# A change to a kernel

A Trainium2 kernel in Tile. Each change is traced through the code before it is run; then its result is given, and at the end why.

## The inputs

From the reference program:

~~~python
D_MODEL = 1024
BATCH = 1
SEQ = 256
DEPTH = 2
N_MIXERS = 2
N_POOL_LAYERS = (DEPTH + 1) // 2
N_DN_LAYERS = DEPTH // 2
RMS_EPS = 1e-6
POOL_WINDOWS = (2, 4, 8, 16)
POOL_GROUPS = len(POOL_WINDOWS)
POOL_GROUP_DIM = D_MODEL // POOL_GROUPS
DN_HEAD_DIM = 128
DN_HEADS = D_MODEL // DN_HEAD_DIM
DN_KEY_DIM = DN_HEADS * DN_HEAD_DIM
DN_CONV = 4
DN_CHUNK = 64
DN_IN_DIM = 4 * DN_KEY_DIM + 2 * DN_HEADS
DENSE_FF = 2816
N_EXPERTS = 8
TOP_K = 2
EXPERT_FF = 3584
DEPTH_2 = 1
MEM_LEN = 256
HD = 64
SB_HEADS = 8
FOX_HEADS = 8
MEM_HEADS = 4
MEM_HD = 128
D_SB = SB_HEADS * HD
D_FOX = FOX_HEADS * HD
D_MEM = MEM_HEADS * MEM_HD
N_BRANCH = 3
D_FF = 4 * D_MODEL
BLOCK_Q = 128
EPS = 1e-6
NEG_INF = -1e30
SPLITS = (D_SB, D_SB, D_SB, D_FOX, D_FOX, D_FOX, FOX_HEADS, D_MEM, N_BRANCH * D_MODEL)
D_IN = sum(SPLITS)
_drawn_inputs = setup_inputs
def setup_inputs(seed=0):
    out = dict(first_inputs(seed))
    for name, value in second_inputs(seed + 1).items():
        if name != "x":
            out[name + "_2"] = value
    return out
def setup_inputs(seed=0):
    import zlib
    import numpy as np
    out = dict(_drawn_inputs(seed))
    spreads = {}
    factors = {'g_mix_norm_2': 5.423,
     'g_mem_norm_2': 8.0,
     'g_fox_q_2': 8.0,
     'g_fox_k_2': 8.0,
     'g_mem_q_2': 8.0,
     'g_mem_k_2': 8.0,
     'g_mlp_norm_2': 9.36}
    for name, (base, spread) in spreads.items():
        noise = np.random.default_rng([zlib.crc32(name.encode()), seed]).standard_normal(out[name].shape)
        drawn = base * np.exp(spread * noise) if base else spread * noise
        out[name] = __import__('jax').numpy.asarray(drawn.astype(out[name].dtype))
    for name, factor in factors.items():
        out[name] = (out[name] * factor).astype(out[name].dtype)
    return out
~~~

## The kernel

This version passes the check below. Parts that the changes do not touch are left out, as marked.

~~~python
import math
from contextlib import ExitStack, contextmanager, nullcontext
import numpy as np
import concourse.bass as bass
import concourse.tile as tile
from concourse import mybir
from concourse._compat import with_exitstack
F32 = mybir.dt.float32
F32R = mybir.dt.float32r
BF16 = mybir.dt.bfloat16
I32 = mybir.dt.int32
AF = mybir.ActivationFunctionType
OP = mybir.AluOpType
AX = mybir.AxisListType
PSUM = bass.MemoryType.PSUM
D = 1024
NT = 256
KD = D // 128
FF0 = 2816
FF1 = 4096
NE = 8
FE = 3584
FFC = (1024, 1024, 1024, 512)
# ... lines 24 to 35 left out
def tblk(name, c0, k=KD, w=128):
    return (name, "t", c0, k, w)
def nrow(name, r0, c0, w, k=1):
    return (name, "n", r0, c0, w, k)
# ... lines 40 to 47 left out
def plan_first():
# ... lines 49 to 53 left out
    for c0 in (0, 512):
        u += [nrow("w_mem_kv_2", k, c0, 512, 2) for k in range(0, KD, 2)]
# ... lines 56 to 63 left out
def plan_moe():
    u, last = [], []
    for e in range(NE):
        f0 = 0
        for w in FFC:
# ... lines 69 to 74 left out
def plan_second():
    w = "w_in_2"
    u = [tblk(w, OFF_FL, KD, 8)]
    def nat(c0):
        return [nrow(w, j, c0, 512, 2) for j in range(0, KD, 2)]
# ... lines 80 to 88 left out
    for c0 in (OFF_FQ, OFF_FK, OFF_FV, OFF_MQ):
        u += nat(c0)
# ... lines 91 to 106 left out
def pack_tiles(units, cap, first=()):
    tiles, cur, n = [], [], 0
    for u in units:
        c = unit_cols(u)
        if n + c > (first[len(tiles)] if len(tiles) < len(first) else cap):
# ... lines 112 to 117 left out
def lay_unit(inp, u):
    w = inp[u[0]][0]
    kind = u[1]
    if kind == "t":
        _, _, c0, k, n = u
        return w[:k * 128, c0:c0 + n].reshape(k, 128, n).transpose(1, 0, 2).reshape(128, k * n)
    if kind == "n":
        _, _, r0, c0, n, k = u
        return w[r0 * 128:(r0 + k) * 128, c0:c0 + n].reshape(k, 128, n).transpose(1, 0, 2).reshape(128, k * n)
    if kind == "g":
        return w[u[2]].reshape(2, 128, 256).transpose(1, 0, 2).reshape(128, 512)
    _, _, e, r, c0, n = u
    return w[e, r * 128:(r + 1) * 128, c0:c0 + n]
def lay_stream(inp, units, cap, first=()):
    tiles = pack_tiles(units, cap, first)
    out = np.empty(128 * sum(n for _, n in tiles), np.float32)
# ... lines 134 to 143 left out
def const_cols():
    p = np.arange(128)[:, None]
    f = np.arange(128)[None, :]
    parts = {}
    parts["ident"] = (p == f)
# ... lines 149 to 151 left out
    parts["ones"] = np.ones((128, 128))
    parts["ones2"] = (p // 64 == f // 64)
    parts["negi"] = np.where(p <= f, 0.0, NEG)
    parts["negs"] = np.where(p < f, 0.0, NEG)
    parts["negc"] = np.where(p >= f, 0.0, NEG)
    parts["iota"] = f + 0 * p
    for s in (1, 2, 4, 8, 16, 32, 64):
        parts["lv%d" % s] = ((p // s) == (f // s) + 1) & ((p // (2 * s)) == (f // (2 * s)))
    parts["m1t"] = ((f // 1) == (p // 1) + 1) & ((p // 2) == (f // 2))
    parts["lt8"] = np.broadcast_to((np.arange(8)[None, :] < np.arange(8)[:, None]).reshape(1, 64), (128, 64))
    icnt = np.zeros((128, 8))
    for g, w in enumerate((2, 4, 8, 16)):
        for t in range(2):
            icnt[:, t * 4 + g] = 1.0 / np.minimum(np.arange(t * 128, t * 128 + 128) + 1, w)
    parts["icnt"] = icnt
# ... lines 167 to 174 stand in the diff
    out = np.zeros((128, 4, 2, 256), np.float32)
    for g, w in enumerate((2, 4, 8, 16)):
        cnt = np.minimum(t + 1, w)
        for sc in range(2):
            d = t - (s + sc * 128)
            out[:, g, sc] = ((d >= 0) & (d < w)) * 1.0 - (d == 0) * cnt
    return out.reshape(128, 2048)
def small_cols(inp):
    parts = {}
# ... lines 184 to 187 left out
    parts["fqg"] = np.concatenate([fq, fq]).reshape(128, 1)
    parts["fkg"] = np.concatenate([fk, fk]).reshape(128, 1)
    parts["mqg"] = inp["g_mem_q_2"][0].reshape(128, 1)
    parts["mkg"] = inp["g_mem_k_2"][0].reshape(128, 1)
    parts["rw"] = inp["moe_router_w"][0].reshape(KD, 128, NE).transpose(1, 0, 2).reshape(128, KD * NE)
    for n, a in (("dtb", "dn_dt_bias"), ("alog", "dn_a_log"), ("rb", "moe_router_b"), ("bf", "b_forget_2")):
        parts[n] = np.broadcast_to(inp[a][0].reshape(1, 8), (128, 8))
# ... lines 195 to 197 left out
def lay_inputs(inputs):
    inp = {k: np.asarray(v) for k, v in inputs.items()}
    rows = np.stack([inp["norm_mix_g"][0], inp["norm_ffn_g"][0], inp["norm_mix_g"][1], inp["norm_ffn_g"][1],
# ... lines 201 to 203 left out
    return {
        "x": np.ascontiguousarray(inp["x"][0]),
        "mem": np.ascontiguousarray(inp["mem_2"][0]),
        "rows": np.ascontiguousarray(rows),
        "small": np.ascontiguousarray(np.concatenate([sm[n] for n, _ in SMALL_COLS], axis=1)),
        "cst": np.concatenate([v for v in const_cols().values()], axis=1),
        "band": band_const(),
        "slots": slot_const(),
# ... lines 212 to 216 left out
def cs(c):
    return slice(c * 128, (c + 1) * 128)
class Stream:
    def __init__(self, kb, units, src, cap, first=(), spare=()):
        self.kb, self.src, self.cap = kb, src, cap
        self.raw = None
        self.tiles = pack_tiles(units, cap, first)
# ... lines 224 to 258 left out
    def nxt(self, expect=None):
# ... lines 260 to 265 left out
        with self.kb.held():
            nc.scalar.copy(hi[:, :n], raw)
            eng.tensor_tensor(lo[:, :n], raw, hi[:, :n].bitcast(F32), op=OP.subtract)
        return hi, lo
class KB:
    def __init__(self, ctx, tc, I, out):
        self.ctx, self.tc, self.I, self.out = ctx, tc, I, out
# ... lines 273 to 275 left out
    def pool(self, name, bufs=1, **kw):
        return self.tc.tile_pool(name=name, bufs=bufs, reuse_waits="tile", **kw)
    def setup(self, wsp):
        nc, I = self.nc, self.I
# ... lines 280 to 287 left out
        x = I["x"].rearrange("(c p) d -> p c d", p=128)
# ... lines 289 to 294 left out
        nc.sync.dma_start(ct[:, :128], I["cst"][:, :128])
        self.C = {}
# ... lines 297 to 306 left out
        self.st = Stream(self, plan_first(), I["w_first"], RAW_D)
        self.stm = Stream(self, plan_moe(), I["w_moe"], RAW_M, FIRST_M)
        self.st2 = Stream(self, plan_second(), I["w_second"], RAW_D, spare=SPARE_2)
        def rest():
            nc.sync.dma_start(ct[:, 128:], I["cst"][:, 128:])
            nc.sync.dma_start(st, I["small"])
# ... lines 313 to 317 left out
    def row(self, i):
        g = self.gp.tile([128, D], F32, name="grow", bufs=2)
        r = self.I["rows"]
        self.nc.sync.dma_start(g, bass.AP(tensor=r.tensor, offset=r.offset + i * D, ap=[[0, 128], [1, D]]))
        return g
    def mm3(self, out, l, r, first, last):
        mm = self.nc.tensor.matmul
        mm(out, l[0], r[0], start=first, stop=False)
        mm(out, l[0], r[1], start=False, stop=False)
        mm(out, l[1], r[0], start=False, stop=last)
    def split_ps(self, hi, lo, ps):
        self.last_hi = self.nc.scalar.copy(hi, ps)
# ... lines 330 to 332 left out
    def first(self, ins, others):
# ... lines 334 to 352 left out
    def guess(self, y, x):
        self.nc.vector.tensor_scalar(y.bitcast(I32), x.bitcast(I32), -0.5, float(0x5F3759DF), op0=OP.mult, op1=OP.add)
    def rsqrt(self, x, pool, cols, name="rq"):
        V = self.nc.vector
# ... lines 357 to 365 left out
        V, pool = self.nc.vector, self.sp
# ... lines 367 to 380 left out
    def square(self, x, out, pool=None):
        j = pool.tile([128, 512], F32, name="junk2", bufs=2) if pool else self.gp.tile([128, 512], F32, name="junk")
        self.last_sq = self.nc.scalar.activation(j, x, AF.Square, scale=1.0 / 32, accum_out=out)
# ... lines 384 to 388 left out
        (self.r if r is None else r)[c] = self.rsqrt1(t, "r%d" % c)
    def norm_t(self, h, g, pool, ps, dst=None, name="xn", tname="xT", tag="pt", r=None, tpool=None, prio=1000,
# ... lines 391 to 397 left out
        for c in range(2):
            with self.soon(prio):
                for q in range(2):
                    sl = slice(q * 512, (q + 1) * 512)
                    self.last_xn = nc.vector.scalar_tensor_tensor(xn[:, c, sl], h[:, c, sl], r[c], g[:, sl],
                                                                  op0=OP.mult, op1=OP.mult)
                    if late and c == 0 and q == 1:
                        self.first(self.last_xn, late)
                    p = ps.tile([128, 4, 128], F32, name=tag)
                    for j in range(4):
                        nc.tensor.transpose(p[:, j], xn[:, c, (4 * q + j) * 128:(4 * q + j + 1) * 128], self.C["ident"])
                    if tight and c == 1 and q == 1:
                        self.first(self.last_xn, los)
# ... lines 411 to 420 left out
    def rows_acc(self, ws, xs, acc, first, last):
        for c in range(2):
            for i, (w, x) in enumerate(zip(ws, xs)):
                for n in range(2):
                    self.mm3(acc[c][n], (x[0][:, c * 128:(c + 1) * 128], x[1][:, c * 128:(c + 1) * 128]),
                             (w[0][:, n * 512:(n + 1) * 512], w[1][:, n * 512:(n + 1) * 512]),
                             first and i == 0, last and i == len(ws) - 1)
    def small_n(self, st, xT, name, n, pool, ps, tag="pt"):
# ... lines 429 to 431 left out
        for k in range(KD):
            ks = slice(k * n, (k + 1) * n)
            self.mm3(p[:n], (w[0][:, ks], w[1][:, ks]), (xT[0][:, k], xT[1][:, k]), k == 0, k == KD - 1)
        t = pool.tile([n, NT], F32, name="sm%d" % n)
        nc.scalar.copy(t, p[:n])
        p = ps.tile([128, 2, n], F32, name=tag)
        for c in range(2):
            nc.tensor.transpose(p[:, c], t[:, cs(c)], self.C["ident"][:n, :n])
        return p
    def lin_n(self, st, xT, acc, name, k=KD, group=4):
        for j in range(0, k, group):
            ws = [st.nxt(name) for _ in range(group)]
            xs = [(xT[0][:, j + i], xT[1][:, j + i]) for i in range(group)]
            self.rows_acc(ws, xs, acc, j == 0, j + group == k)
    def acc_tiles(self, ps):
        return [[ps.tile([128, 512], F32, name="acc%d%d" % (c, n)) for n in range(2)] for c in range(2)]
    def add_acc(self, acc):
        self.late = []
        for c in range(2):
            with self.soon(1000):
                for n in range(2):
                    s = self.h[:, c, n * 512:(n + 1) * 512]
                    ins = self.nc.vector.tensor_tensor(s, acc[c][n], s, op=OP.add)
# ... lines 455 to 457 left out
    def pool_layer(self, st):
        nc, tc, I = self.nc, self.tc, self.I
        with self.pool("pl", 1) as pl, self.pool("plps", 4, space=PSUM) as ps, \
                self.pool("placc", 1, space=PSUM) as pa:
            xn, xT = self.norm_t(self.h, self.g0, pl, ps)
            acc = self.acc_tiles(pa)
            self.lin_n(st, xT, acc, "pool_w_in")
            self.rest()
            band = pl.tile([128, 4, 2, NT], F32, name="band")
            nc.sync.dma_start(band, I["band"].rearrange("p (g s t) -> p g s t", g=4, s=2))
            bandr = pl.tile([128, 4, 2, NT], F32R, name="bandr")
            nc.scalar.copy(bandr, band)
            uh = pl.tile([128, 2, D], F32R, name="uh")
            ul = pl.tile([128, 2, D], F32R, name="ul")
            for c in range(2):
                for n in range(2):
                    s = slice(n * 512, (n + 1) * 512)
                    self.split_ps(uh[:, c, s], ul[:, c, s], acc[c][n])
            mh = pl.tile([128, KD, NT], F32R, name="mh", tag="xTh")
            ml = pl.tile([128, KD, NT], F32R, name="ml", tag="xTl")
            for b in range(0, KD, 2):
                p = ps.tile([128, 2, NT], F32, name="pt")
                for r in range(2):
                    ch = slice((b + r) * 128, (b + r + 1) * 128)
# ... lines 482 to 487 left out
            wg = [st.nxt("pool_w_group") for _ in range(4)]
            for c in range(2):
                for q in range(2):
                    p = ps.tile([128, 2, NT], F32, name="pt")
                    for r in range(2):
                        gi = 2 * q + r
                        for k in range(2):
                            self.mm3(p[:, r], (mh[:, 2 * gi + k, c * 128:(c + 1) * 128],
                                               ml[:, 2 * gi + k, c * 128:(c + 1) * 128]),
                                     (wg[gi][0][:, k * 256:(k + 1) * 256], wg[gi][1][:, k * 256:(k + 1) * 256]),
# ... lines 498 to 506 left out
    def ffn(self, st, row, pairs, up, down, gate=None, last=False, at=-1, extra=None):
        nc, tc = self.nc, self.tc
        with self.pool("ff", 1) as pl, self.pool("ffps", 4, space=PSUM) as ps, \
                self.pool("ffacc", 1, space=PSUM) as pa:
# ... lines 511 to 514 left out
            acc = self.acc_tiles(pa)
            prev = None
            def block(name):
                p = ps.tile([128, 2, NT], F32, name="pt")
# ... lines 519 to 521 left out
            for i in range(pairs + 1):
                cur = None
                if i == at:
                    with self.behind():
                        extra(ps)
                if i < pairs:
                    t = pl.tile([128, 2, NT], F32, name="hid", bufs=2)
                    if gate:
                        pg = block(gate)
                        nc.scalar.activation(t, pg, AF.Silu)
                        pu = block(up)
                        nc.vector.tensor_tensor(t, pu, t, op=OP.mult)
                    else:
                        pu = block(up)
# ... lines 536 to 541 left out
                if prev:
                    ws = [st.nxt(down) for _ in range(2)]
                    self.rows_acc(ws, [(prev[0][:, r], prev[1][:, r]) for r in range(2)], acc, i == 1, i == pairs)
                prev = cur
            if not last:
                self.add_acc(acc)
                return
            o = self.out.rearrange("(c p) d -> p c d", p=128)
            for c in range(2):
                for n in range(2):
                    sl = slice(n * 512, (n + 1) * 512)
                    nc.vector.tensor_tensor(self.h[:, c, sl], acc[c][n], self.h[:, c, sl], op=OP.add)
                    (nc.sync, nc.scalar)[n].dma_start(o[:, c, sl], self.h[:, c, sl])
    def deltanet(self, st):
        tc = self.tc
        with self.pool("dn", 1) as pl, self.pool("dnps", 2, space=PSUM) as pa, \
                self.pool("dnpm", 1, space=PSUM) as pm:
# ... lines 559 to 565 left out
    def dn_decay(self, st, xT, pl, pm):
        nc, C = self.nc, self.C
        mm = nc.tensor.matmul
        V = nc.vector
# ... lines 570 to 575 left out
        nc.scalar.activation(e, e, AF.Exp, scale=-1.0)
        V.tensor_scalar(e, e, 1.0, None, op0=OP.add)
# ... lines 578 to 586 left out
        nc.scalar.copy(gc, p)
# ... lines 588 to 594 left out
        V.tensor_tensor(ekd, p, gc, op=OP.subtract)
        nc.scalar.activation(ekd, ekd, AF.Exp)
        return beta, gd, gc, ngc, egc, ekd
    def dn_core(self, st, xT, dec, pl, wk, pa, pm):
        nc, C = self.nc, self.C
        mm = nc.tensor.matmul
        V = nc.vector
        beta, gd, gc, ngc, egc, ekd = dec
        def proj(part, hp):
            ps = pa.tile([128, 2, NT], F32, name="pt")
# ... lines 605 to 607 left out
        def conv(part, hp, y):
            ps = proj(part, hp)
            for r in range(2):
                blk = part * 8 + 2 * hp + r
                cw = C["conv"][:, blk * 4:blk * 4 + 4]
                nc.scalar.activation(y[:, r], ps[:, r], AF.Copy, scale=cw[:, 3:4])
# ... lines 614 to 617 left out
            nc.scalar.activation(y, y, AF.Silu)
        def normed(part, hp, y):
            p = pm.tile([128, 4, 128], F32, name="pn", bufs=2)
            for i, (r, c) in enumerate(CH):
                nc.tensor.transpose(p[:, i], y[:, r, cs(c)], C["ident"])
# ... lines 623 to 632 left out
            for i, (r, c) in enumerate(CH):
                nc.tensor.transpose(p[:, r, cs(c)], n[:, i], C["ident"])
            nc.scalar.copy(y, p)
            if part == 1:
                kd = wk.tile([128, 2, 128], F32, name="kdec", bufs=4)
                for r in range(2):
                    h = 2 * hp + r
                    nc.scalar.activation(kd[:, r], n[:, 2 * r], AF.Copy, scale=ekd[:, 0, h:h + 1])
# ... lines 641 to 665 left out
        for hp in range(4):
# ... lines 667 to 669 left out
            nc.scalar.activation(z, proj(3, hp), AF.Silu)
            outs.append((self.dn_out(hp, prep[hp], vT, wk, pm, beta, egc), z))
        oT = (pl.tile([128, KD, NT], F32R, name="oTh", tag="xTh"), pl.tile([128, KD, NT], F32R, name="oTl", tag="xTl"))
        acc = [[pm.tile([128, 512], F32, name="pn", bufs=2) for n in range(2)],
               [pm.tile([128, 512], F32, name="pm%d" % n) for n in range(2)]]
        for hp in range(4):
            o, z = outs[hp]
            p = pa.tile([128, 4, 128], F32, name="pt")
            for i in range(4):
                nc.tensor.transpose(p[:, i], o[:, i], C["ident"])
# ... lines 680 to 682 left out
            ws = [st.nxt("dn_w_out") for _ in range(2)]
            xs = [(oT[0][:, 2 * hp + i], oT[1][:, 2 * hp + i]) for i in range(2)]
            self.rows_acc(ws, xs, acc, hp == 0, hp == 3)
        self.add_acc(acc)
    def softplus(self, out, x, pool, shape):
        nc, V = self.nc, self.nc.vector
# ... lines 689 to 692 left out
        nc.scalar.activation(e, e, AF.Exp, scale=-1.0)
        V.tensor_scalar(u, e, 1.0, None, op0=OP.add)
        V.tensor_scalar(d, u, -1.0, None, op0=OP.add)
        V.tensor_tensor(d, e, d, op=OP.subtract)
        nc.scalar.activation(e, u, AF.Ln)
        V.reciprocal(u, u)
        V.tensor_tensor(d, d, u, op=OP.mult)
        V.tensor_tensor(e, e, d, op=OP.add)
        V.scalar_tensor_tensor(out, x, 0.0, e, op0=OP.max, op1=OP.add)
    def dn_solve(self, hp, qT, kT, wk, pm, beta, dt):
        nc, C = self.nc, self.C
        mm, V = nc.tensor.matmul, nc.vector
# ... lines 705 to 719 left out
        V.tensor_tensor(QK, p, dt, op=OP.mult)
# ... lines 721 to 723 left out
        V.tensor_tensor(W, b4(C["ident"]), W, op=OP.subtract)
        for s, Q in self.lev.items():
# ... lines 726 to 730 left out
            for i in range(4):
                nc.tensor.transpose(p[:, i], W[:, i], C["ident"])
            nc.scalar.copy(packed(T), even(p))
# ... lines 734 to 741 left out
            r = slice(0, Q.shape[2])
# ... lines 743 to 746 left out
    def dn_out(self, hp, prep, vT, wk, pm, beta, egc):
        nc, C = self.nc, self.C
        mm, V = nc.tensor.matmul, nc.vector
# ... lines 750 to 753 left out
        for i, (r, c) in enumerate(CH):
            nc.tensor.transpose(p[:, i], vT[:, r, cs(c)], C["ident"])
        v = wk.tile([128, 4, 128], F32, name="vnat", bufs=1)
        nc.scalar.copy(v, p)
# ... lines 758 to 761 left out
        for r in range(2):
            h = 2 * hp + r
            nc.scalar.activation(vn[:, 2 * r], p[:, r], AF.Copy, scale=beta[:, 0, h:h + 1])
# ... lines 765 to 767 left out
        S = wk.tile([128, 2, 128], F32, name="state")
        nc.scalar.copy(S, p[:, :2])
# ... lines 770 to 775 left out
        for r in range(2):
            h = 2 * hp + r
            nc.scalar.activation(qs[:, r], p[:, r], AF.Copy, scale=egc[:, 1, h:h + 1])
            nc.scalar.activation(qs[:, 2 + r], p[:, 2 + r], AF.Copy, scale=egc[:, 1, h:h + 1])
# ... lines 780 to 783 left out
        for r in range(2):
            h = 2 * hp + r
            nc.scalar.activation(vn[:, 2 * r + 1], p[:, r], AF.Copy, scale=beta[:, 1, h:h + 1])
# ... lines 787 to 790 left out
        for r in range(2):
            nc.scalar.copy(o[:, 2 * r], p[:, 2 * r])
# ... lines 793 to 801 left out
    def route(self, pl, rp, ps):
        nc, tc, C, V = self.nc, self.tc, self.C, self.nc.vector
        st = self.st
        mm = nc.tensor.matmul
        g = self.row(3)
        trisb = rp.tile([128, 128], BF16, name="trisb")
        onesb = rp.tile([128, 128], BF16, name="onesb")
        nc.gpsimd.tensor_copy(trisb, C["tris"])
        nc.gpsimd.tensor_copy(onesb, C["ones"])
# ... lines 811 to 819 stand in the diff
                sl = slice(q * 512, (q + 1) * 512)
                ins = V.tensor_tensor(hg[:, c, sl], self.h[:, c, sl], g[:, sl], op=OP.mult)
                if c == 0 and q == 1:
                    self.first(ins, self.late + [self.sts[0]])
                p = ps.tile([128, 4, 128], F32, name="pt")
                for j in range(4):
                    nc.tensor.transpose(p[:, j], hg[:, c, (4 * q + j) * 128:(4 * q + j + 1) * 128], C["ident"])
                copied = nc.scalar.copy(hT[:, 4 * q:4 * q + 4, cs(c)], p)
            if c == 0:
                self.first(copied, [self.sqs[1, 0], self.sqs[1, 1]])
# ... lines 830 to 833 left out
            p = ps.tile([128, NE], F32, name="pt")
            for k in range(KD):
                mm(p, hT[:, k, cs(c)], C["rw"][:, k * NE:(k + 1) * NE], start=k == 0, stop=k == KD - 1)
            V.scalar_tensor_tensor(lg[:, c], p, self.r[c], C["rb"], op0=OP.mult, op1=OP.add)
            V.tensor_scalar(self.hn[:, c], hg[:, c], self.r[c], None, op0=OP.mult)
        rank = rp.tile([128, 2, NE], F32, name="rank")
        gt = rp.tile([128, 2, NE, NE], F32, name="gt")
        eq = rp.tile([128, 2, NE, NE], F32, name="eq")
        lb = lg[:, :, None, :].to_broadcast([128, 2, NE, NE])
        l1 = lg[:, :, :, None].to_broadcast([128, 2, NE, NE])
        V.tensor_tensor(gt, lb, l1, op=OP.is_gt)
        V.tensor_tensor(eq, lb, l1, op=OP.is_equal)
        V.tensor_tensor(eq, eq, C["lt8"].rearrange("p (a b) -> p a b", a=NE)[:, None].to_broadcast([128, 2, NE, NE]),
                        op=OP.mult)
        V.tensor_tensor(gt, gt, eq, op=OP.add)
        V.tensor_reduce(rank, gt, axis=AX.X, op=OP.add)
        self.sel = pl.tile([128, 2, NE], F32, name="sel")
        selb = rp.tile([128, 2, NE], BF16, name="selb")
        V.tensor_scalar(selb, rank, 2.0, None, op0=OP.is_lt)
        p = ps.tile([128, 3, NE], F32, name="pt")
# ... lines 854 to 858 left out
        self.pos = pl.tile([128, 3, NE], F32, name="pos")
        V.tensor_copy(self.pos, p)
        V.tensor_scalar(self.sel, rank, 2.0, None, op0=OP.is_lt)
        m = rp.tile([128, 2], F32, name="mx")
        V.tensor_reduce(m, lg, axis=AX.X, op=OP.max)
        V.tensor_tensor(lg, lg, m[:, :, None].to_broadcast([128, 2, NE]), op=OP.subtract)
        nc.scalar.activation(lg, lg, AF.Exp)
        self.gates = pl.tile([128, 2, NE], F32, name="gates")
        self.weigh = lg, pl.tile([128, 2], F32, name="sg")
    def gate(self):
        V = self.nc.vector
        lg, m = self.weigh
        V.tensor_tensor(lg, lg, self.sel, op=OP.mult)
        V.tensor_reduce(m, lg, axis=AX.X, op=OP.add)
        V.reciprocal(m, m)
        V.tensor_tensor(self.gates, lg, m[:, :, None].to_broadcast([128, 2, NE]), op=OP.mult)
    def mem_norm(self, rp, ps):
        nc = self.nc
        mem = rp.tile([128, 2, D], F32, name="mem")
        m = self.I["mem"].rearrange("(c p) d -> p c d", p=128)
# ... lines 879 to 884 left out
    def memory(self, st, pa, pm):
        nc, C = self.nc, self.C
        acc = [pm.tile([128, 512], F32, name="pn", bufs=2) for _ in range(2)]
        self.heads(self.nat512(st, self.mT, "w_mem_kv_2", acc), 4, C["mkg"], self.mk, self.rp, pa)
        acc = [pm.tile([128, 512], F32, name="pm%d" % i) for i in range(2)]
        for c, p in enumerate(self.nat512(st, self.mT, "w_mem_kv_2", acc)):
            nc.scalar.copy(self.mv[:, c], p)
    def gather(self, e, wk, pt):
        nc, C, V = self.nc, self.C, self.nc.vector
        mm = nc.tensor.matmul
        oh = wk.tile([128, 2, 128], F32, name="oh")
        for c in range(2):
            ins = V.tensor_scalar(oh[:, c], C["iota"], self.pos[:, c, e:e + 1], self.sel[:, c, e:e + 1],
# ... lines 898 to 900 left out
                self.gate()
        xg = wk.tile([128, KD, 128], F32, name="xg")
        for q in range(2):
            p = pt.tile([128, 4, 128], F32, name="pt")
            for j in range(4):
                for c in range(2):
                    mm(p[:, j], self.hn[:, c, (4 * q + j) * 128:(4 * q + j + 1) * 128], oh[:, c],
                       start=c == 0, stop=c == 1)
            nc.scalar.copy(xg[:, 4 * q:4 * q + 4], p)
# ... lines 910 to 942 stand in the diff
        st = self.stm
        self.pins[2] = 0
# ... lines 945 to 990 stand in the diff
                main(p, xg, wg, w // 2)
                hid = wk.tile([128, 512], F32, name="hid")
                nc.scalar.activation(hid[:, :w // 2], p[:, :w // 2], AF.Silu)
                wu = [st.plain("moe_w_up") for _ in range(KD)]
# ... lines 995 to 1007 stand in the diff
                    lists[e + 1] = self.gather(e + 1, wk, pt)
            if prev:
                e0, c0, hT, hTx = prev
                if c0 == 0:
                    acc[e0] = pd.tile([128, 512], F32, name="dacc")
                wd = [st.plain("moe_w_down") for _ in range(FFC[c0] // 128)]
                for f, wf in enumerate(wd):
                    s, j = divmod(f, len(wd) // 2)
                    for n in range(2):
                        mm(acc[e0][n * 64:(n + 1) * 64], hT[:, j, s * 64:(s + 1) * 64], wf[:, n * 512:(n + 1) * 512],
                           start=c0 == 0 and f == 0, stop=c0 == len(FFC) - 1 and f == len(wd) - 1)
            if i < len(chunks):
                p = pt.tile([128, 4, 128], F32, name="pt")
                for j in range(w // 256):
# ... lines 1022 to 1051 stand in the diff
                if e0 == 4:
                    self.rare(pg, pt, pd)
            prev = cur
    def block2(self, st):
        nc, V = self.nc, self.nc.vector
        with self.pool("b2", 1) as pl, ExitStack() as first:
            px = first.enter_context(self.pool("b2x", 1))
            with self.pool("b2ps", 3, space=PSUM) as pa, self.pool("b2pm", 1, space=PSUM) as pm:
                xT, finish = self.entry(px, pl, pa)
                lf, nF = self.forget(st, xT, pl, pm)
                q, k, v = self.qkv(pl)
                for b in range(4):
                    p = self.pair_t(st, xT, "w_in_2", pa)
                    nc.scalar.activation(q[:, b], p[:, 0], AF.Copy, scale=0.125)
                    nc.scalar.copy(k[:, b], p[:, 1])
# ... lines 1067 to 1069 left out
                first.close()
# ... lines 1071 to 1075 left out
    def nat(self, st, xT, pa, t):
        acc = [pa.tile([128, 512], F32, name="pt") for _ in range(2)]
        for c, p in enumerate(self.nat512(st, xT, "w_in_2", acc)):
            self.nc.scalar.copy(t[:, c], p)
        return [t[:, c] for c in range(2)]
    def entry(self, px, pl, ps):
        nc, V = self.nc, self.nc.vector
# ... lines 1083 to 1087 left out
        def scale(eng, c, q):
# ... lines 1089 to 1091 left out
        for c in range(2):
            scale(nc.gpsimd, c, 0)
            square(0, c, 0)
        self.first(scale(V, 0, 1), self.late)
        scale(V, 1, 1)
# ... lines 1097 to 1116 left out
        p = pa.tile([128, 2, NT], F32, name="pt")
# ... lines 1118 to 1120 left out
    def nat512(self, st, xT, name, acc):
        for k in range(0, KD, 2):
            w = st.nxt(name)
            for c in range(2):
                cs = slice(c * 128, (c + 1) * 128)
                for r in range(2):
                    self.mm3(acc[c], (xT[0][:, k + r, cs], xT[1][:, k + r, cs]),
                             (w[0][:, r * 512:(r + 1) * 512], w[1][:, r * 512:(r + 1) * 512]),
                             k + r == 0, k + r == KD - 1)
        return acc
    def heads(self, ps2, n, gain, out, wk, ps, tag="pt", bufs=None):
        nc, V = self.nc, self.nc.vector
        w = 512 // n
        for c in range(2):
# ... lines 1135 to 1137 left out
            V.tensor_reduce(s, sq.rearrange("p (h d) -> p h d", h=n), axis=AX.X, op=OP.add)
# ... lines 1139 to 1143 left out
            for j in range(4):
                nc.tensor.transpose(p[:, j], sq[:, j * 128:(j + 1) * 128], self.C["ident"])
            nc.scalar.activation(out[:, :, cs(c)], p, AF.Copy, scale=gain)
    def forget(self, st, xT, pl, pm):
        nc, C, V = self.nc, self.C, self.nc.vector
        mm = nc.tensor.matmul
# ... lines 1150 to 1160 left out
        nc.scalar.copy(nF, p)
        return lf, nF
    def mix(self, st, xT, first, lf, nF, pl, wk, pa, pm):
        nc, C, V = self.nc, self.C, self.nc.vector
# ... lines 1165 to 1182 left out
        q, k, v = first
# ... lines 1184 to 1196 left out
        self.heads(nat(pl.tile([128, 2, 512], F32, name="mqn", tag="v2", bufs=2)), 4, C["mqg"], mq, wk, pm, tag="pr", bufs=2)
# ... lines 1198 to 1204 left out
        acc = [[pm.tile([128, 512], F32, name="pz", bufs=2) for n in range(2)],
               [pm.tile([128, 512], F32, name="pr", bufs=2) for n in range(2)]]
        for g in range(2):
# ... lines 1208 to 1210 left out
            ws = [st.nxt("w_out_2") for _ in range(4)]
            self.rows_acc(ws, [(t[0][:, i], t[1][:, i]) for i in range(4)], acc, g == 0, g == 1)
        self.add_acc(acc)
    def put_o(self, o, hb, po, wk):
        self.split_ps(o[0][:, hb], o[1][:, hb], po)
    def stick(self, hb, q, k, v, o, wk, pm):
        nc, C, V = self.nc, self.C, self.nc.vector
        mm = nc.tensor.matmul
        po = pm.tile([128, NT], F32, name="po")
        for r in range(2):
            ps = slice(r * 64, (r + 1) * 64)
# ... lines 1222 to 1225 left out
            nc.scalar.copy(z, pz)
            e = wk.tile([128, 384], F32, name="sbe", tag="e2")
            nc.scalar.activation(e, z, AF.Abs)
            nc.scalar.activation(e, e, AF.Exp, scale=-1.0)
# ... lines 1230 to 1246 left out
    def fox(self, hb, q, k, v, lf, nF, o, wk, pm):
        nc, C, V = self.nc, self.C, self.nc.vector
        mm = nc.tensor.matmul
        po = pm.tile([128, NT], F32, name="po")
        for r in range(2):
            h = 2 * hb + r
            ps = slice(r * 64, (r + 1) * 64)
# ... lines 1254 to 1262 left out
            nc.scalar.copy(fr[:, 128:256], pf[:, 0:128])
# ... lines 1264 to 1272 left out
            for c, s in enumerate((slice(0, 128), slice(128, 384))):
                V.tensor_reduce(m[:, c:c + 1], z[:, s], axis=AX.X, op=OP.max, negate=True)
                nc.scalar.activation(z[:, s], z[:, s], AF.Exp, bias=m[:, c:c + 1], accum_out=l[:, c:c + 1])
            V.reciprocal(l, l)
            for c, s in enumerate((slice(0, 128), slice(128, 384))):
                V.tensor_scalar(z[:, s], z[:, s], l[:, c:c + 1], None, op0=OP.mult)
            for j in range(3):
                nc.tensor.transpose(pT[:, j * 128:(j + 1) * 128], z[:, j * 128:(j + 1) * 128], C["ident"])
            pt = wk.tile([128, 384], F32, name="fxp", tag="s2")
            nc.scalar.copy(pt, pT)
# ... lines 1283 to 1285 left out
    def mematt(self, hh, mq, mk, mv, o, wk, pm):
        nc, C, V = self.nc, self.C, self.nc.vector
        mm = nc.tensor.matmul
# ... lines 1289 to 1294 left out
        V.tensor_reduce(m, pz, axis=AX.X, op=OP.max)
        V.tensor_scalar(m, m, -sc, None, op0=OP.mult)
        z = wk.tile([128, 2, NT], F32, name="mmz", tag="z2")
        for c in range(2):
            nc.scalar.activation(z[:, c], pz[:, c], AF.Exp, bias=m[:, c:c + 1], scale=sc, accum_out=l[:, c:c + 1])
# ... lines 1300 to 1303 left out
        for c in range(2):
            for s in range(2):
                nc.tensor.transpose(pT[:, s, c * 128:(c + 1) * 128], z[:, c, s * 128:(s + 1) * 128], C["ident"])
        pt = wk.tile([128, 2, NT], F32, name="mmp", tag="s2")
        nc.scalar.copy(pt, pT)
        po = pm.tile([128, NT], F32, name="po")
        for s in range(2):
            mm(po, mv[:, s, hh * 128:(hh + 1) * 128], pt[:, s], start=s == 0, stop=s == 1)
        self.put_o(o, hh, po, wk)
    def rare(self, pg, pt, pd):
        t = self.stm.where[self.stm.i][0]
# ... lines 1315 to 1323 stand in the diff
        index = {u: i for i, u in enumerate(sm.units)}
        def unit(u):
            t, c = sm.where[index[u]]
            n, w = sm.tiles[t][1], unit_cols(u)
            r = rs[sum(used) % 3]
            used.append(1)
            nc.sync.dma_start(r[:, :w], bass.AP(tensor=sm.src.tensor, offset=sm.src.offset + sm.offs[t] * 128 + c,
                                                ap=[[n, 128], [1, w]]))
            return r
        room = [sm.raw.tile([128, RAW_M], F32, name="raw") for _ in range(2)]
        misc, xg, hid, hT, y, *rs = [t[:, i:i + 1024] for t in room for i in range(0, RAW_M, 1024)]
        used = []
# ... lines 1336 to 1342 stand in the diff
                                op0=OP.is_equal, op1=OP.mult)
            for q in range(2):
                p = pt.tile([128, 512], F32, name="pt")
                for j in range(4):
                    for c in range(2):
                        mm(p[:, j * 128:(j + 1) * 128], self.hn[:, c, (4 * q + j) * 128:(4 * q + j + 1) * 128],
                           oh[:, c], start=c == 0, stop=c == 1)
                nc.scalar.copy(xg[:, q * 512:(q + 1) * 512], p)
            p = pt.tile([128, 260], F32, name="pt")
            for c in range(2):
                nc.tensor.transpose(p[:, c * 128:(c + 1) * 128], oh[:, c], C["ident"])
# ... lines 1354 to 1360 stand in the diff
                for part, name in enumerate(("moe_w_gate", "moe_w_up")):
                    p = [pg.tile([128, 512], F32, name=n) for n in ("pg", "pu")]
                    for k in range(KD):
                        w = unit((name, "e", e, k, f0, fw))
                        for s in halves:
                            mm(p[s], xg[:, k * 128:(k + 1) * 128], w[:, s * 512:(s + 1) * 512],
                               start=k == 0, stop=k == KD - 1)
                    for s in halves:
                        hs = hid[:, s * 512:(s + 1) * 512]
                        if part == 0:
                            nc.scalar.activation(hs, p[s], AF.Silu)
                        else:
                            V.tensor_tensor(hs, p[s], hs, op=OP.mult)
                for s in halves:
                    p = pt.tile([128, 512], F32, name="pt")
                    for j in range(4):
                        nc.tensor.transpose(p[:, j * 128:(j + 1) * 128], hid[:, (4 * s + j) * 128:(4 * s + j + 1) * 128],
                                            C["ident"])
                    nc.scalar.copy(hT[:, s * 512:(s + 1) * 512], p)
                for k in range(fw // 128):
                    w = unit(("moe_w_down", "e", e, f0 // 128 + k, 0, D))
                    for s in range(2):
                        mm(acc[s], hT[:, k * 128:(k + 1) * 128], w[:, s * 512:(s + 1) * 512],
                           start=f0 == 0 and k == 0, stop=f0 + fw == FE and k == fw // 128 - 1)
                f0 += fw
            for s in range(2):
                ys = y[:, s * 512:(s + 1) * 512]
                nc.scalar.activation(ys, acc[s], AF.Copy, scale=oht[:, 256:257])
                for t in range(2):
                    p = pt.tile([128, 512], F32, name="pt")
# ... lines 1391 to 1394 left out
def build(ctx, tc, I, out):
    kb = KB(ctx, tc, I, out)
# ... lines 1397 to 1401 left out
    with kb.pool("mkv") as mkp:
# ... lines 1403 to 1406 left out
        kb.ffn(kb.st, 1, 11, "ffn_w_up", "ffn_w_down", gate="ffn_w_gate", at=6,
               extra=lambda ps: kb.mem_norm(rp, ps))
        kb.deltanet(kb.st)
        with kb.pool("moe") as pl:
            with kb.pool("rt") as rp, kb.pool("rtps", 4, space=PSUM) as ps:
# ... lines 1412 to 1436 left out
~~~

## The check

Each version is built for the chip and then run in the instruction-level simulator with its race detector on. The run must end, and the outputs must be finite and agree with the reference within bounds. A version can fail by a data race, a semaphore race, a deadlock, NaN or inf, wrong values, a read of memory that it has not written, or a refusal by the build. The simulator fills memory that was never written with NaN and refuses most reads of bytes that still belong to an earlier tile. Tile gives a tile its slot at its first write; tiles of one tag take their slots in the order in which the code first writes them, while other ready work may be reordered; a deadlock over slots is found when the kernel is built.

## Change 1, to the kernel above

~~~diff
--- before.py
+++ after.py
@@ -167,8 +167,7 @@
     return {k: np.ascontiguousarray(v, dtype=np.float32) for k, v in parts.items()}
 def slot_const():
     f = np.broadcast_to(np.arange(128), (128, 128))
-    quad = np.arange(128)[:, None] // 32 == np.arange(4)
-    return np.concatenate([f % 64, 64 + f % 32, 96 + f % 32, quad], axis=1).astype(np.float32)
+    return np.concatenate([f % 64, 64 + f % 32], axis=1).astype(np.float32)
 def band_const():
     s = np.arange(128)[:, None]
     t = np.arange(256)[None, :]
@@ -811,9 +810,8 @@
         hT = rp.tile([128, KD, NT], F32, name="hgT")
         hg = rp.tile([128, 2, D], F32, name="hg")
         self.hn = pl.tile([128, 2, D], F32, name="hn")
-        slots = pl.tile([128, 388], F32, name="slots")
-        nc.sync.dma_start(slots, self.I["slots"])
-        C["iotas"], C["quad"] = slots[:, :384], slots[:, 384:]
+        C["iotas"] = pl.tile([128, 256], F32, name="slots")
+        nc.sync.dma_start(C["iotas"], self.I["slots"])
         lg = pl.tile([128, 2, NE], F32, name="lg")
         for c in range(2):
             for q in range(2):
@@ -910,33 +908,23 @@
         return xg
     def spread(self, e, wk, pt):
         nc, C, V = self.nc, self.C, self.nc.vector
-        og = wk.tile([128, 2, 384], F32, name="og", bufs=1)
+        og = wk.tile([128, 2, 256], F32, name="og", bufs=1)
         for c in range(2):
             V.tensor_scalar(og[:, c], C["iotas"], self.pos[:, c, e:e + 1], self.gates[:, c, e:e + 1],
                             op0=OP.is_equal, op1=OP.mult)
-        p = pt.tile([128, 2, 128], F32, name="pt")
-        for t in range(2):
-            nc.tensor.transpose(p[:, t], og[:, t, 0:128], C["ident"])
-        first = wk.tile([128, 2, 128], F32, name="og1")
-        nc.scalar.copy(first, p)
         p = pt.tile([128, 2, 2, 128], F32, name="pt")
         for r in range(2):
             for t in range(2):
-                nc.tensor.transpose(p[:, r, t], og[:, t, (r + 1) * 128:(r + 2) * 128], C["ident"])
-        more = wk.tile([128, 4, 2, 2, 128], F32, name="og2", bufs=1)
-        for n in range(4):
-            nc.scalar.activation(more[:, n], p, AF.Copy, scale=C["quad"][:, n:n + 1])
-        return first, more
+                nc.tensor.transpose(p[:, r, t], og[:, t, r * 128:(r + 1) * 128], C["ident"])
+        slots = wk.tile([128, 2, 2, 128], F32, name="ogs")
+        nc.scalar.copy(slots, p)
+        return slots[:, 0], slots[:, 1]
     def experts(self, raws):
-        with self.pool("mogu", 1, space=PSUM) as pg, self.pool("most", 2, space=PSUM) as pt, \
+        with self.pool("mogu", 1, space=PSUM) as pg, self.pool("most", 3, space=PSUM) as pt, \
                 self.pool("mody", 1, space=PSUM) as pd:
             with self.pool("mow", 2) as wk:
                 self.expert_loop(wk, pg, pt, pd)
             raws.close()
-    def lists(self, rounds, run):
-        for r in range(2):
-            with self.tc.If(rounds > r):
-                run(r)
     def expert_loop(self, wk, pg, pt, pd):
         nc, C, V = self.nc, self.C, self.nc.vector
         mm = nc.tensor.matmul
@@ -945,46 +933,43 @@
         lists, spreads = {0: self.gather(0, wk, pt)}, {}
         cnt = wk.tile([128, 1], F32, name="cntf", bufs=1)
         self.cnti = wk.tile([128, 1], I32, name="cnti", bufs=1)
-        more = wk.tile([128, NE], F32, name="more", bufs=1)
-        rnd = wk.tile([128, NE], I32, name="rounds", bufs=1)
-        V.tensor_scalar(more, self.pos[:, 2], 64.0, None, op0=OP.is_gt)
-        V.scalar_tensor_tensor(more, self.pos[:, 2], 96.0, more, op0=OP.is_gt, op1=OP.add)
-        V.tensor_copy(rnd, more)
+        counts = wk.tile([128, NE], I32, name="counts", bufs=1)
+        V.tensor_copy(counts, self.pos[:, 2])
         V.tensor_reduce(cnt, self.pos[:, 2], axis=AX.X, op=OP.max)
         V.tensor_copy(self.cnti, cnt)
-        gx, ux = [pg.tile([128, 2, 256], F32, name=n) for n in ("gx", "ux")]
-        dx = self.dx = pd.tile([128, 2, 256], F32, name="dx")
-        for t in (gx, ux, dx):
+        gx = pg.tile([128, 2, 256], F32, name="gx")
+        self.dx = pd.tile([128, 512], F32, name="dx")
+        dx = self.dx[:, :256]
+        for t in (gx, self.dx):
             V.memset(t, 0.0)
         chunks = [(e, c) for e in range(NE) for c in range(len(FFC))]
         acc = {}
-        rounds = {}
+        count = {}
         prev = None
         def main(p, xg, ws, w):
             for k in range(KD):
                 for s in range(2):
                     mm(p[s * 64:(s + 1) * 64, :w], xg[:, k, 0:64], ws[k][:, s * w:(s + 1) * w],
                        start=k == 0, stop=k == KD - 1)
-        def extra(p, r, xg, ws, w):
+        def extra(r, xg, ws, w):
             for k in range(KD):
                 for q in range(4):
-                    mm(p[q * 32:(q + 1) * 32, r, :w], xg[:, k, 64 + 32 * r:96 + 32 * r], ws[k][:, q * w:(q + 1) * w],
+                    mm(gx[q * 32:(q + 1) * 32, r, :w], xg[:, k, 64:96], ws[k][:, q * w:(q + 1) * w],
                        start=k == 0, stop=k == KD - 1, skip_group_check=True)
-        def extra_down(r, hTx, ws, c):
+        def extra_down(hTx, ws, c):
             n = len(ws) // 4
             for f, w in enumerate(ws):
                 g, j = divmod(f, n)
                 for q in range(4):
-                    mm(dx[q * 32:(q + 1) * 32, r], hTx[:, r, j, g * 32:(g + 1) * 32], w[:, q * 256:(q + 1) * 256],
-                       start=r == 0 and c == 0 and f == 0, stop=c == len(FFC) - 1 and f == len(ws) - 1,
-                       skip_group_check=True)
+                    mm(dx[q * 32:(q + 1) * 32], hTx[:, j, g * 32:(g + 1) * 32], w[:, q * 256:(q + 1) * 256],
+                       start=c == 0 and f == 0, stop=c == len(FFC) - 1 and f == len(ws) - 1, skip_group_check=True)
         for i in range(len(chunks) + 1):
             cur = None
             if i < len(chunks):
                 e, c = chunks[i]
                 w = FFC[c]
                 if c == 0:
-                    rounds[e] = nc.values_load(rnd[0:1, e:e + 1], engines=(mybir.EngineType.PE,), min_val=0, max_val=2)
+                    count[e] = nc.values_load(counts[0:1, e:e + 1], engines=(mybir.EngineType.PE,), min_val=0, max_val=NT)
                 xg = lists[e]
                 wg = [st.plain("moe_w_gate") for _ in range(KD)]
                 p = pg.tile([128, 512], F32, name="pg")
@@ -995,13 +980,12 @@
                 p = pg.tile([128, 512], F32, name="pu")
                 main(p, xg, wu, w // 2)
                 V.tensor_tensor(hid[:, :w // 2], p[:, :w // 2], hid[:, :w // 2], op=OP.mult)
-                def up(r):
-                    extra(gx, r, xg, wg, w // 4)
-                    extra(ux, r, xg, wu, w // 4)
-                self.lists(rounds[e], up)
-                hidx = wk.tile([128, 2, 256], F32, name="hidx")
-                nc.scalar.activation(hidx[:, :, :w // 4], gx[:, :, :w // 4], AF.Silu)
-                V.tensor_tensor(hidx[:, :, :w // 4], ux[:, :, :w // 4], hidx[:, :, :w // 4], op=OP.mult)
+                with self.tc.If(count[e] > 64):
+                    extra(0, xg, wg, w // 4)
+                    extra(1, xg, wu, w // 4)
+                hidx = wk.tile([128, 256], F32, name="hidx")
+                nc.scalar.activation(hidx[:, :w // 4], gx[:, 0, :w // 4], AF.Silu)
+                V.tensor_tensor(hidx[:, :w // 4], gx[:, 1, :w // 4], hidx[:, :w // 4], op=OP.mult)
                 if c == 1:
                     spreads[e] = self.spread(e, wk, pt)
                 if c == 2 and e + 1 < NE:
@@ -1022,30 +1006,29 @@
                     nc.tensor.transpose(p[:, j], hid[:, j * 128:(j + 1) * 128], C["ident"])
                 cur_hT = wk.tile([128, 4, 128], F32, name="hT")
                 nc.scalar.copy(cur_hT[:, :w // 256], p[:, :w // 256])
-                p = pt.tile([128, 2, 2, 128], F32, name="pt")
-                for r in range(2):
-                    for j in range(w // 512):
-                        nc.tensor.transpose(p[:, r, j], hidx[:, r, j * 128:(j + 1) * 128], C["ident"])
-                cur_hTx = wk.tile([128, 2, 2, 128], F32, name="hTx")
-                V.tensor_copy(cur_hTx[:, :, :w // 512], p[:, :, :w // 512])
+                p = pt.tile([128, 2, 128], F32, name="pt")
+                for j in range(w // 512):
+                    nc.tensor.transpose(p[:, j], hidx[:, j * 128:(j + 1) * 128], C["ident"])
+                cur_hTx = wk.tile([128, 2, 128], F32, name="hTx")
+                V.tensor_copy(cur_hTx[:, :w // 512], p[:, :w // 512])
                 cur = (e, c, cur_hT, cur_hTx)
             if prev:
-                self.lists(rounds[e0], lambda r: extra_down(r, hTx, wd, c0))
+                with self.tc.If(count[e0] > 64):
+                    extra_down(hTx, wd, c0)
             if prev and c0 == len(FFC) - 1:
-                first, more2 = spreads.pop(e0)
+                first, more = spreads.pop(e0)
                 y = wk.tile([128, 512], F32, name="y", bufs=1)
                 nc.scalar.copy(y, acc.pop(e0))
-                yx = wk.tile([128, 2, 256], F32, name="yx", bufs=1)
+                yx = wk.tile([128, 256], F32, name="yx", bufs=1)
                 V.tensor_copy(yx, dx)
                 for t in range(2):
                     ps = [pt.tile([128, 512], F32, name="pt") for _ in range(2)]
                     for n in range(2):
                         mm(ps[n], first[n * 64:(n + 1) * 64, t], y[n * 64:(n + 1) * 64], start=True, stop=True)
-                    def add(r):
-                        for n in range(4):
-                            mm(ps[n // 2][:, (n % 2) * 256:(n % 2 + 1) * 256], more2[:, n, r, t], yx[:, r],
-                               start=False, stop=True, skip_group_check=True)
-                    self.lists(rounds[e0], add)
+                    for n in range(4):
+                        q = slice(n * 32, (n + 1) * 32)
+                        mm(ps[n // 2][:, (n % 2) * 256:(n % 2 + 1) * 256], more[q, t], yx[q],
+                           start=False, stop=True, skip_group_check=True)
                     for n in range(2):
                         hs = self.h[:, t, n * 512:(n + 1) * 512]
                         self.late = [V.tensor_tensor(hs, ps[n], hs, op=OP.add)]
@@ -1315,9 +1298,10 @@
         while self.stm.next_load < min(t + RAWS_M - 2, len(self.stm.tiles)):
             self.stm.load()
         most = self.nc.values_load(self.cnti[0:1, 0:1], min_val=0, max_val=NT)
-        with self.tc.If(most > 128):
-            self.overflow(pg, pt, pd)
-    def overflow(self, pg, pt, pd):
+        for first in (96, 224):
+            with self.tc.If(most > first):
+                self.overflow(first, pg, pt, pd)
+    def overflow(self, first, pg, pt, pd):
         nc, C, V = self.nc, self.C, self.nc.vector
         mm = nc.tensor.matmul
         sm = self.stm
@@ -1336,7 +1320,7 @@
         pos = misc[:, 0:2 * NE].rearrange("p (c e) -> p c e", c=2)
         oh = misc[:, 128:384].rearrange("p (c t) -> p c t", c=2)
         oht = misc[:, 512:769]
-        V.tensor_scalar(pos, self.pos[:, 0:2], -128.0, None, op0=OP.add)
+        V.tensor_scalar(pos, self.pos[:, 0:2], -float(first), None, op0=OP.add)
         for e in range(NE):
             for c in range(2):
                 V.tensor_scalar(oh[:, c], C["iota"], pos[:, c, e:e + 1], self.sel[:, c, e:e + 1],
@@ -1354,7 +1338,7 @@
             for c in range(2):
                 mm(p[:, 256:257], oh[:, c], self.gates[:, c, e:e + 1], start=c == 0, stop=c == 1)
             nc.scalar.copy(oht, p[:, :257])
-            acc = [pd.tile([128, 512], F32, name="dacc"), self.dx.rearrange("p r d -> p (r d)")]
+            acc = [pd.tile([128, 512], F32, name="dacc"), self.dx]
             f0 = 0
             for fw in FFC:
                 halves = range(fw // 512)
~~~

### Trace

1. The diff, hunk by hunk.
 - `slot_const`: 388 columns become 256, `f % 64` and `64 + f % 32`; `quad` goes.
 - `route`: tile `slots` becomes [128, 256] and is bound to `C["iotas"]`.
 - `spread`: `og` becomes [128, 2, 256]; one PSUM tile "pt" and one copy into `ogs` [128, 2, 2, 128]; the masked copies go.
 - `experts`: pool "most" goes from 2 to 3 bufs; `lists` goes.
 - `expert_loop`: `rounds` becomes `counts`; `ux` goes and `gx` holds gate at index 0 and up at index 1; `dx` is [128, 512], with 256 columns used.
 - `extra`, `extra_down`, `hidx`, `hTx`, `yx`: the r dimension goes.
 - Combine: the masked K=128 matmuls under an If become four unconditional K=32 matmuls over partition slices.
 - `rare`/`overflow`: two Ifs with `first` = 96 and 224; the second accumulator is `self.dx`.

2. PSUM space. Before: pg, pu, gx, ux (4), pt (2), dacc, dx (2), 8 banks. After: pg, pu, gx (3), pt (3), dacc, dx (2), 8 banks. `gx` is 2·256·4 = 2048 bytes, one bank; `dx` is 2048 bytes. It fits, and SBUF use shrinks.

3. Do slots still cover every token? `main` takes `xg[:, k, 0:64]`, slots 0 to 63. `extra` takes 64:96, slots 64 to 95. Overflow subtracts 96 and matches `iota` 0 to 127, so 96 to 223; then 224 to 351. Positions stay below 256. `most > 96` means that slot 96 exists, and `most > 224` the same for 224. Coverage has no gap or overlap.

4. Who writes the new names? `C["iotas"]` is filled whole by `nc.sync.dma_start(C["iotas"], self.I["slots"])`. The declaration of input "slots" is in left-out lines, so its shape cannot be checked there; the array has 256 columns. `counts` is written by `V.tensor_copy(counts, self.pos[:, 2])` before `values_load`, with bounds 0 to 256. Both are ordered by Tile dependencies.

5. `gx` as one bank for gate and up. `extra(0, ...)` runs k=0 to 7 on columns 0 to w//4, each quadrant q with `start` at k=0. Then `extra(1, ...)` starts at the same banks and quadrants. Does its start destroy the gate sums? By the Trainium skill's PSUM page, a start clears bits over the bank and quadrant, not data, and the gate group has ended. The activation reads intact data. At w//4 = 256 the halves are columns 0..255 and 256..511; at w=512 they are 128 wide. With count ≤ 64 the bank holds the memset zeros or older finite values. Closed.

6. Down path. For w=1024, `hidx` has 256 columns and two transposes fill `p[:, 0:2]`. `len(ws)` = 8, n = 2; f=0 gives g=0, j=0; f=5 gives g=2, j=1; f=7 gives g=3, j=1. Feature f·128 = g·256 + j·128 matches the packing of `extra`. For w=512, n=1 and j=0 only, matching one transpose. Each q lands on its own quadrant of `dx`, and start is set at c=0, f=0 for each q. These are column tiles with K=128, so all use the same rows. Closed.

7. Is the unconditional combine harmful when count ≤ 64? `og` columns 128..255 compare `pos` with 64 to 95; no selected token of such an expert has that position. An unselected token with such a pos would need a zero gate, and `gate` multiplies by `self.sel`. So `more` is zero; `yx` is finite since `V.memset(t, 0.0)` covers the whole `self.dx`. Zero times finite adds nothing. Closed.

8. Layout of the combine. After the transpose, partition q·32+j of `slots[:, 1]` is slot 64+j. `yx[q*32+j]` is slot 64+j at output columns q·256 and on. `more[q, t]` is [32, 128], `yx[q]` is [32, 256], and the destination is `ps[n // 2][:, (n % 2) * 256:...]`. Bases 0, 32, 64 and 96 are legal row tiles. The arithmetic is right.

9. Which rows and banks do these matmuls use? First trip, t=0:
 - start matmuls: `first[0:64, t]`, rows 0-63, into ps[0]; rows 64-127 into ps[1]. Different row tiles, different banks.
 - n=0: rows 0-31 into ps[0] columns 0..255.
 - n=1: rows 32-63 into ps[0] columns 256..511.
 - n=2: rows 64-95 into ps[1] columns 0..255.
 - n=3: rows 96-127 into ps[1] columns 256..511.
 Each output spans all 128 partitions. Do n=0 and n=1 run at the same time? The tensor engine page has matmuls on distinct row groups running concurrently, starting about 4 ns apart. Queue order gives start and end order, not separation. At 256 columns each they overlap almost wholly. Both write bank ps[0], all four quadrants; disjoint columns do not help.

10. Does anything separate them? The PSUM page says two TensorE writes from different row tiles of one tiling mode into one bank × quadrant raise the collision error at 4 or more fp32 columns. Tile gives two TensorE instructions queue order only and does not guard row tiles. No semaphore or intervening instruction sits between n=0 and n=1; both read `more` and `yx`, finished earlier. In the removed form, `more2[:, n, r, t]` had K=128, masked by `quad`, so every one of these matmuls used all rows and none could overlap another. The mask that kept the quadrants apart without row tiles is what this change removes. The suspicion stands. The same pair repeats for t=1 and for all eight experts, whatever the counts, since no If encloses it.

11. `overflow` called twice. Each call takes two tiles of the raw tag, as `room`. Loads are held to `min(t + RAWS_M - 2, ...)`, leaving two slots; the second call needs the first `room` released, and its last accessor precedes it in program order. Slots come from free ones, so no cycle shows. `acc` uses `self.dx` as [128, 512] after `V.tensor_copy(yx, dx)` for expert 4; expert 5 starts `dx` afresh or multiplies it by zeros. Closed on the printed lines.

12. Weighing. Slot coverage, indices, PSUM space and stale values close. What remains is the pair n=0 and n=1, and likewise n=2 and n=3: concurrent row tiles writing one PSUM bank on every expert, with nothing ordering them. It is met first at the end of expert 0 and on any schedule that keeps the pair adjacent. The forecast is a PSUM bank conflict reported as a data race; the remaining doubt is whether the race detector models row tiles.

Verdict before the run: it fails with a data race (chance of passing: 21 in 100).

### Result

The version failed with a data race.

~~~text
PsumBankConflict: PSUM bank conflict (core 0): PE WRITE(pt_6138) and the earlier PE WRITE(pt_6138) both use PSUM bank 3, partitions 0-31, and nothing orders them: the earlier instruction is PE instruction #3368 and engine PE is only synchronized with PE instructions through #3365. PSUM collision: two Tensor Engine matmuls from different row tiles (stationary operands at SBUF partitions 0 and 32, tiling mode 32x128) write the same PSUM bank quadrant (partitions 0-127 and 0-127) without ordering. The PE array runs different row tiles of one tiling mode concurrently; on trn2 this is NRT error 1004 (PSUM_COLLISION) at 4 or more fp32 columns per matmul and silently wrong sums at 1-2 columns.
Prior Instruction I-6142 :  PE Matmult wait:S[DVE_49]>=722 out=[dt.float32@pt_6138_set:[[512, 128], [1, 256]]] in=[dt.float32@yx_6136_set:[[256, 32], [1, 256]], dt.float32@ogs_5531_set+256:[[512, 32], [1, 128]]] start_tensor_calc=False stop_tensor_calc=True tile_size=(32, 128) tile_position=(0, 0) 
Current Instruction I-6143 :  PE Matmult out=[dt.float32@pt_6138_set+256:[[512, 128], [1, 256]]] in=[dt.float32@yx_6136_set+8192:[[256, 32], [1, 256]], dt.float32@ogs_5531_set+16640:[[512, 32], [1, 128]]] start_tensor_calc=False stop_tensor_calc=True tile_size=(32, 128) tile_position=(32, 0)  update:S[PE_49]+=4
~~~

## Trying a fix

Steps 9 and 10 found it: I-6142 and I-6143 are n=0 and n=1, row tiles 0 and 32, both writing `pt_6138`. The repair must use all 128 rows per matmul; a block-diagonal `yx` does that without `quad` masks or extra PSUM banks.

~~~diff
--- before.py
+++ after.py
@@ -941,5 +941,6 @@
         self.dx = pd.tile([128, 512], F32, name="dx")
         dx = self.dx[:, :256]
-        for t in (gx, self.dx):
+        yx = wk.tile([128, 1024], F32, name="yx", bufs=1)
+        for t in (gx, self.dx, yx):
             V.memset(t, 0.0)
         chunks = [(e, c) for e in range(NE) for c in range(len(FFC))]
@@ -1020,13 +1021,13 @@
                 y = wk.tile([128, 512], F32, name="y", bufs=1)
                 nc.scalar.copy(y, acc.pop(e0))
-                yx = wk.tile([128, 256], F32, name="yx", bufs=1)
-                V.tensor_copy(yx, dx)
+                for n in range(4):
+                    q = slice(n * 32, (n + 1) * 32)
+                    V.tensor_copy(yx[q, n * 256:(n + 1) * 256], dx[q])
                 for t in range(2):
                     ps = [pt.tile([128, 512], F32, name="pt") for _ in range(2)]
                     for n in range(2):
                         mm(ps[n], first[n * 64:(n + 1) * 64, t], y[n * 64:(n + 1) * 64], start=True, stop=True)
-                    for n in range(4):
-                        q = slice(n * 32, (n + 1) * 32)
-                        mm(ps[n // 2][:, (n % 2) * 256:(n % 2 + 1) * 256], more[q, t], yx[q],
+                    for n in range(2):
+                        mm(ps[n], more[:, t], yx[:, n * 512:(n + 1) * 512],
                            start=False, stop=True, skip_group_check=True)
                     for n in range(2):
~~~

Each added matmul now spans all rows, so no two different row tiles of one tiling mode write one bank with only queue order between them. Column block q is nonzero only on partitions 32q to 32q+31, keeping the sums. `yx` grows from 1 to 4 KiB per partition, below the 8 KiB freed by `og2`. The memset supplies the other blocks, and each expert rewrites only the diagonal. The remaining risks are the 64-row matmul followed by a full-row one, and the doubled overflow path. Chance of passing: 87 in 100.

The patched version passed the check.

The run confirms that full-height combine matmuls remove the conflict and that the wider `yx`, its memset and the four diagonal copies build and give right values; the patched version was not run on a chip. The patch cures the fault. "The repair must use all 128 rows per matmul" is too strong: separate banks, or a wait between the tiles, would also do.

## Why change 1 failed

The rule is the one that the message and the Trainium skill's PSUM page both state: different row tiles of one tiling mode may not write one bank × quadrant at once. Tile, for its part, gives two TensorE instructions queue order only. Before the change, the stationary operand masked by `quad` and spanning 128 partitions (`more2[:, n, r, t]`) protected these lines. A chip would be harmed: error 1004 at 4 or more columns; here there are 256.

The trace in hindsight. Steps 9 and 10 decided it. The `first` matmuls with K=64 were row tiles already, kept apart by separate banks, as step 9 says. The result settles step 12's doubt "whether the race detector models row tiles": it does. Step 4 left the declaration of input "slots" open on left-out lines, and step 11 rested partly on `load` and the number of raw slots, likewise left out; the patched version keeps those lines and passed.

To carry over. When a change replaces full-height matmuls by matmuls over partition slices of 32 or 64, list the row tile and the PSUM bank of each, and check that no two different row tiles of one tiling mode write one bank × quadrant with only queue order between them.
